# A change to a kernel

A Trainium2 kernel in raw Bass. Each change is traced through the code before it is run; then its result is given, and at the end why.

## The inputs

From the reference program:

~~~python
D_MODEL = 1024
BATCH = 1
SEQ = 256
DEPTH = 2
CHUNK = 64
HEAD_DIM = 64
N_HEADS_ATTN = 8
N_IDX_HEADS = 4
IDX_DIM = 64
TOPK_MAX = 256
Q_BLOCK = 64
N_HEADS_RET = 4
N_HEADS_MLSTM = 4
CONV_WIDTH = 4
ROPE_THETA = 10000.0
N_EXPERTS = 16
N_GROUPS = 4
EXPERTS_PER_GROUP = N_EXPERTS // N_GROUPS
TOP_K_EXPERTS = 2
D_FF_EXPERT = 256
LN_EPS = 1e-5
MIX_ATTN = N_HEADS_ATTN * HEAD_DIM
MIX_RET = N_HEADS_RET * HEAD_DIM
MIX_MLSTM = N_HEADS_MLSTM * HEAD_DIM
D_MIX = MIX_ATTN + MIX_RET + MIX_MLSTM
DEEPNORM_ALPHA = (2.0 * DEPTH) ** 0.25
DEEPNORM_BETA = (8.0 * DEPTH) ** -0.25
SPLIT_SIZES = (
    MIX_ATTN, MIX_ATTN, MIX_ATTN,
    N_IDX_HEADS * IDX_DIM, IDX_DIM, N_IDX_HEADS,
    MIX_RET, MIX_RET, MIX_RET, MIX_RET,
    MIX_MLSTM, MIX_MLSTM, MIX_MLSTM, MIX_MLSTM,
    N_HEADS_MLSTM, N_HEADS_MLSTM,
)
IN_PROJ_WIDTH = sum(SPLIT_SIZES)
SPLIT_OFFSETS = tuple(int(v) for v in np.cumsum((0,) + SPLIT_SIZES)[:-1])
SPLIT_POINTS = SPLIT_OFFSETS[1:]
BLOCK = 128
def setup_inputs(seed=0):
    out = dict(first_inputs(seed))
    for name, value in second_inputs(seed + 1).items():
        if name != "x":
            out[name + "_2"] = value
    return out
def setup_inputs(seed=0):
    import zlib
    import numpy as np
    out = dict(_drawn_inputs(seed))
    spreads = {}
    factors = {'i_bias': 64.0,
     'conv_b': 4.193,
     'lam_k1_2': 5.04,
     'lam_q2_2': 3.417,
     'lam_k2_2': 3.135,
     'gmlp_ln_b_2': 5.255,
     'swa_sinks_2': 4.212,
     'g_ple_gate_2': 4.403}
    for name, (base, spread) in spreads.items():
        noise = np.random.default_rng([zlib.crc32(name.encode()), seed]).standard_normal(out[name].shape)
        drawn = base * np.exp(spread * noise) if base else spread * noise
        out[name] = __import__('jax').numpy.asarray(drawn.astype(out[name].dtype))
    for name, factor in factors.items():
        out[name] = (out[name] * factor).astype(out[name].dtype)
    return out
~~~

## The kernel

This version passes the check below. Parts that the changes do not touch are left out, as marked.

~~~python
from contextlib import ExitStack
import concourse.bass as bass
from concourse import mybir
import numpy as np
F32 = mybir.dt.float32
F32R = mybir.dt.float32r
I32 = mybir.dt.int32
U32 = mybir.dt.uint32
ALU = mybir.AluOpType
ACT = mybir.ActivationFunctionType
AX = mybir.AxisListType
P = 128
D = 1024
SEQ = 256
TT = SEQ // P
KT = D // P
DEPTH = 2
HD = 64
HALF = HD // 2
N = 512
# ... lines 21 to 36 left out
NR = 4
NE = 16
NG = 4
EG = NE // NG
FE = 256
# ... lines 42 to 56 left out
BLOCKS = [(1, 2, 3)] + [tuple(range(b * EG, b * EG + EG)) for b in range(1, NG + 1)]
NB = len(BLOCKS)
NU = BLOCKS[-1][-1] + 1
# ... lines 60 to 65 left out
GS = 4
GW_MAX = 520
ARENA = 15400
SMALL = 736
DS = 2
FS = 4
# ... lines 72 to 78 left out
EARLY_K = 1
# ... lines 80 to 87 left out
AHEAD = (0, 1)
AS = 8
IN_EXPERTS = ([("ada", 10), ("ada", 11), ("next", 2), ("next", 3)], [("ada", 10), ("ada", 11)])
PIECES = (
    {3: 2, 4: 3, 5: 2, 6: 2, 7: 3, 8: 2, 9: 1, 10: 3, 11: 2, 12: 2, 13: 1, 14: 3, 15: 3, 16: 3},
# ... lines 93 to 98 stand in the diff
    kind, c = IN_EXPERTS[l][j]
    return f"{kind}{c}"
def summed_in(l, n):
    units = piece_units(l)
    return next((j for j in range(len(IN_EXPERTS[l])) if units[KT * j + KT - 1] == n - 1), None)
def ring_order():
    order = []
    for l, s in enumerate(FIRST):
        names = {0: "ada0 ada2 ada1 idx aq ada3 ak ada4 ada5 av ada6 mqk ada7 mvo rqk ada8 ada9 rvg wo0 wo1",
                 1: "idx aq ada4 ak ada5 av ada6 mqk ada7 mvo rqk ada8 ada9 rvg wo0 wo1"}[l].split()
        for n in range(NU):
            names.append(f"gu{n}")
        order += [(s, n) for n in names + ["dd"]]
    for s in SECOND:
        order += [(s, n) for n in ["avcv", "aq", "ak", "buv", "cqk", "wo0", "wo1"]]
        order += [(s, f"gu{e}") for e in range(NF)] + [(s, "pg0"), (s, "pg1")]
    return order
def down_order():
    order = []
    for s in SECOND:
        order += [(s, f"dn{e}") for e in range(NF)] + [(s, "up")]
# ... lines 120 to 139 left out
def constants():
# ... lines 141 to 171 left out
    rows = np.zeros((NR, NR, P), np.float32)
# ... lines 173 to 176 left out
class Done:
    def __init__(self, sem, known):
        self.sem, self.known, self.n, self.stage, self.marks = sem, known, 0, None, {}
    def begin(self, stage):
        self.stage = stage
        self.also("begin")
    def step(self, name=None, stage=None):
        self.n += 1
        if name is not None:
            self.also(name, stage)
        return 1
    def also(self, name, stage=None):
        stage = stage or self.stage
        assert (stage, name) not in self.marks, (stage, name)
        self.marks[stage, name] = self.n
    def of(self, stage, name):
        return self.known[stage, name] if self.known else 1
    def at(self, by, name):
        return self.of(by.stage, name)
    def now(self):
        return self.n
class Ring:
# ... lines 199 to 202 left out
        for c, (stage, name) in enumerate(order):
            total[c % slots] += 16 * transfers(stage, name)
            self.count[stage, name] = total[c % slots]
    def slot(self, stage, name):
        return self.place[stage, name] % self.slots
    def sem(self, stage, name):
        return self.sems[self.slot(stage, name)]
    def level(self, stage, name):
        return self.count[stage, name]
# ... lines 212 to 214 left out
def program(nc, ins, out, known):
    ctx = ExitStack()
    with ctx:
        def sb(name, shape, dt=F32):
            return ctx.enter_context(nc.sbuf_tensor(name, shape, dt))
        def sb_parts(name, shape):
            with nc.sbuf_tensor(name, shape, F32) as whole:
                pass
            return whole, ctx.enter_context(nc.sbuf_tensor(f"{name}_parts", shape, F32R))
        def sem(name):
            return ctx.enter_context(nc.semaphore(name))
        pe, dve, act, sp, pool = nc.tensor, nc.vector, nc.scalar, nc.sync, nc.gpsimd
        slots_x = nc.dram_tensor("slots_x", (SLOTS, D), F32).ap()
        slots_y = nc.dram_tensor("slots_y", (SLOTS, D), F32).ap()
        slots_gate = nc.dram_tensor("slots_gate", (SLOTS, EG), F32).ap()
        gring, gring_rest = sb_parts("gring", [P, GS, KT, GW_MAX])
        dring, dring_rest = sb_parts("dring", [P, DS, FE // P, D])
        x = sb("x", [P, TT, D])
        hT, hT_parts = sb_parts("hT", [P, KT, SEQ])
        o_cat, o_cat_parts = sb_parts("o_cat", [P, TT, D])
# ... lines 235 to 241 stand in the diff
        cosf = sb("cosf", [P, TT, HD])
        sinf = sb("sinf", [P, TT, HD])
        cact = sb("cact", [P, KT])
        wr, wr_parts = sb_parts("wr", [P, (KT - 1) * NE + P])
        wr_hi, wr_hi_parts = sb_parts("wr_hi", [P, (KT - 1) * NE + P])
        br = sb("br", [P, NE])
        ex, ex_parts = sb_parts("ex", [P, 3, TT * FE])
        sact = ex[:, 0, :].rearrange("p (t f) -> p t f", t=TT)
        hid = ex[:, 1, :].rearrange("p (t f) -> p t f", t=TT)
        hidT = ex_parts[:, 2, :].rearrange("p (t f n) -> p t f n", t=TT, f=FE // P)
        prm = ex[:, 1, 0:2 * P].rearrange("p (a n) -> p a n", a=2)
        small = sb("small", [P, SMALL])
        tmp = sb("tmp", [P, 2, N])
        arena, arena_parts = sb_parts("arena", [P, ARENA])
# ... lines 256 to 260 left out
        def buf(*shape, of=arena):
            size = int(np.prod(shape))
            a = of[:, used[0]:used[0] + size]
            used[0] += size
            assert used[0] <= ARENA, used[0]
            if len(shape) == 2:
                a = a.rearrange("p (a b) -> p a b", a=shape[0])
            elif len(shape) == 3:
                a = a.rearrange("p (a b c) -> p a b c", a=shape[0], b=shape[1])
            return a
# ... lines 271 to 276 left out
        psum = ctx.enter_context(nc.psum_tensor("psum", [P, 8, N], F32))
        tensor_done, vector_done, scalar_done = sem("tensor_done"), sem("vector_done"), sem("scalar_done")
        g_landed = [sem(f"g_landed{i}") for i in range(GS)]
        d_landed = [sem(f"d_landed{i}") for i in range(DS)]
        a_landed = [sem(f"a_landed{i}") for i in range(AS)]
        p_landed = [sem(f"p_landed{i}") for i in range(PS)]
        f_landed = [sem(f"f_landed{i}") for i in range(FS)]
# ... lines 284 to 291 left out
        const_loaded, stored, waited = sem("const_loaded"), sem("stored"), sem("waited")
# ... lines 293 to 298 left out
        T = Done(tensor_done, known.get("T"))
        V = Done(vector_done, known.get("V"))
        A = Done(scalar_done, known.get("A"))
        S = Done(None, known.get("S"))
        Q = Done(None, known.get("Q"))
        G = Ring(g_landed, GS, ring_order())
        DN = Ring(d_landed, DS, down_order())
        DF = Ring(f_landed, FS, first_down_order())
# ... lines 307 to 310 left out
        def g_rest(stage, name):
            return gring_rest[:, G.slot(stage, name)]
# ... lines 313 to 342 left out
        def take(name, reader, bank=None, pair=False):
# ... lines 344 to 348 left out
            for done, stage, mark in dict.fromkeys(on_bank[b] for b in banks if b in on_bank):
                pe.wait_ge(done.sem, done.of(stage, mark))
# ... lines 351 to 381 left out
        qT2, kT2 = buf(3, SEQ), buf(3, SEQ)
        cT2 = buf(4, SEQ)
        avcv, buv, vn, wsT = buf(TT, N), buf(TT, N), buf(TT, GW), buf(GG, P)
        pT2 = buf(2, N)
        hn2, sq2 = buf(TT * DH, HD), buf(TT * DH, HD)
        sm2 = buf(PAIR_SLOTS, N)
# ... lines 388 to 390 left out
        aq_hi = [arena_parts[:, a:a + 4 * 384].rearrange("p (k n) -> p k n", k=4) for a in (at_sm2, at_sm2 - 4 * 384)]
# ... lines 392 to 395 left out
        w_hi = [buf(KT, N, of=arena_parts) for _ in range(2)]
        d_hi = [buf(FE // P, D, of=arena_parts) for _ in range(2)]
        hidT_lo = buf(TT, FE // P, P, of=arena_parts)
        assert used[0] <= tail, (used[0], tail)
        used[0] = free
        piece_slots = [arena[:, tail + i * N:tail + (i + 1) * N] for i in range(PS)]
        assert tail + PS * N <= free
# ... lines 403 to 410 stand in the diff
        y_hi, y_lo = cblock_parts[:, 1152:1152 + D], hT_parts[:, 0:D // SEQ, :].rearrange("p k n -> p (k n)")
        slots_of = arena_parts[:, at_T + FE:at_T + FE + SEQ]
# ... lines 413 to 418 stand in the diff
        used[0] = tail
        h_hi = (o_cat_parts[:, :, :].rearrange("p t (k n) -> p t k n", n=P),
                buf(TT, KT, P, of=arena_parts))
        h_hi3 = arena_parts[:, 2 * KT * N:2 * KT * N + TT * D].rearrange("p (t k n) -> p t k n", t=TT, n=P)
        h_lo = hT_parts
        mod = [sc(KT) for _ in range(4)]
        folded = {"mix": (sc(KT), sc(KT)), "ffn": (sc(KT), sc(KT))}
# ... lines 426 to 455 left out
        def transposed(tag, src, t, at, ready=None):
# ... lines 457 to 486 left out
        def wait_weights(name, q):
            pe.wait_ge(vector_done, V.at(T, ("lo", name, q)))
        def half_tokens(ps, t, name, hi, q):
            w, w_rest = rounded(T.stage, name, q), g_rest(T.stage, name)
# ... lines 491 to 493 left out
        def half_features(ps, name, hi, c0, at, q, first, final):
            w, w_rest = rounded(T.stage, name, q), g_rest(T.stage, name)
# ... lines 496 to 501 left out
        def transposed_parts(tag, src, t, at, before, mark):
            halves = [take((tag, t, h), V, at + h) for h in range(2)]
            pe.wait_ge(vector_done, V.of(before, mark))
# ... lines 505 to 508 left out
        def upper_product(ps, hi, t, name, w_of, rest, started=True):
# ... lines 510 to 515 left out
        def lower_product(ps, t, name, w_of):
            for k in range(KT):
                pe.wait_ge(vector_done, V.at(T, (name, "lo", t, k)))
# ... lines 519 to 527 left out
        def split_product(ps, hi, lo, w, w_rest, start, stop):
            nc.tensor.matmul(ps, hi, w, start=start, stop=False)
            nc.tensor.matmul(ps, hi, w_rest, start=False, stop=False)
            return nc.tensor.matmul(ps, lo, w, start=False, stop=stop)
        def feature_product(ps, w, c0, m, at):
            for k in range(KT):
                last = nc.tensor.matmul(ps[0:m, at:at + SEQ], w[:, k, c0:c0 + m], hT[:, k, :],
                                        start=k == 0, stop=k == KT - 1)
# ... lines 536 to 543 stand in the diff
            for k in ks:
                if k % 4 == 0:
                    pe.wait_ge(vector_done, V.at(T, ("hT2", "parts", t, k // 4)))
                last = split_product(psum[:, t, :], h_hi[stage[0] == "b"][:, t, k, :], h_lo[:, k, t * P:(t + 1) * P],
                                     w[:, k, :], w_rest[:, k, 0:N], k == 4, k == 3)
            return last
        def pe_experts(ne, stage):
            hi = h_hi[stage[0] == "b"]
            def gu(e, t, ks=range(KT)):
                if t:
                    pe.wait_ge(vector_done, V.at(T, ("hid", e - 1, 1)))
                w, w_rest = w_hi[e % 2], g_rest(stage, f"gu{e}")
                for k in ks:
                    if t == 0 and k % 4 == 0:
                        pe.wait_ge(vector_done, V.at(T, ("parts", e, k // 4)))
                    last = split_product(psum[:, t, :], hi[:, t, k, :], h_lo[:, k, t * P:(t + 1) * P],
                                         w[:, k, :], w_rest[:, k, 0:N], k == 0, k == KT - 1)
                last.then_inc(tensor_done, T.step((f"gu{t}", e)))
            def tr(e, t):
                pe.wait_ge(vector_done, V.at(T, ("hid", e, t)))
                for f in range(FE // P):
                    last = nc.tensor.transpose(psum[:, 2 + t, f * P:(f + 1) * P], hid[:, t, f * P:(f + 1) * P], ident)
                last.then_inc(tensor_done, T.step(("tr", e, t)))
            def dn(e, t):
                pe.wait_ge(vector_done, V.at(T, ("hidT", e, t)))
                w, w_rest = d_hi[e % 2], d_rest(stage, f"dn{e}")
# ... lines 570 to 574 left out
                last.then_inc(tensor_done, T.step((f"dn{t}", e)))
# ... lines 576 to 589 left out
        def pe_first(l):
# ... lines 591 to 643 left out
            if l == 0:
                pe.wait_ge(vector_done, V.of("start", "cact"))
# ... lines 646 to 701 left out
                last.then_inc(tensor_done, T.step((name, "T", t)))
# ... lines 703 to 988 left out
            def first_features():
                lower, upper = take(("xg0", 0, 0), V, 6), take(("xg0", 0, 1), A, 7)
                pe.wait_ge(vector_done, V.at(T, "first slots"))
# ... lines 992 to 997 left out
            def first_gates():
                pe.wait_ge(vector_done, V.at(T, "gates of slots"))
# ... lines 1000 to 1004 left out
                last.then_inc(tensor_done, T.step("slot gates"))
            def gate_up(ps, n, t, ks=range(KT), first=0):
                w, w_rest = w_hi[n % 2], g_rest(stage, f"gu{n}")
# ... lines 1008 to 1013 left out
            def first_unit(n):
# ... lines 1015 to 1020 left out
                last.then_inc(tensor_done, T.step(("gu", n)))
            def unit_gate_up(n):
# ... lines 1023 to 1027 left out
                pe.wait_ge(vector_done, V.at(T, ("hid", n - 2) if n - 2 >= DENSE else ("up read", 0, n % 2)))
                pe.sem_inc(waited)
                gate_up(psum[:, n % 2, :], n, b % 2).then_inc(tensor_done, T.step(("gu", n)))
            def hid_transposed(ps, src, mark):
                for f in range(FE // P):
                    last = nc.tensor.transpose(ps[:, f * P:(f + 1) * P], src[:, f * P:(f + 1) * P], ident)
                last.then_inc(tensor_done, T.step(mark))
            def unit_tr(n):
                pe.wait_ge(vector_done, V.at(T, ("hid", n)))
                hid_transposed(psum[:, 2 + n % 2, :], hid[:, n % 2, :], ("tr", n))
            def dense_tr(e, t):
                pe.wait_ge(vector_done, V.at(T, ("dense hid", e, t)))
                pe.sem_inc(waited)
                pe.wait_ge(scalar_done, A.at(T, ("hidT", NU - 1 if t else NU - 3)))
                hid_transposed(psum[:, DENSE_BANK, :], dense_hid[:, e, t, :], ("dense tr", e, t))
            def down(at, hT_of, w, first, final):
                for f in range(FE // P):
                    for h in range(2):
# ... lines 1046 to 1058 stand in the diff
                if e == 0:
# ... lines 1060 to 1070 stand in the diff
                for h in range(2):
                    nc.tensor.matmul(psum[:, 4 + 2 * t + h, :], ident, yg[:, t, h * N:(h + 1) * N], start=False, stop=False)
                for h in range(2):
                    pe.wait_ge(vector_done, V.at(T, ("out", LAST, h)))
                    for y in (y_hi, y_lo):
# ... lines 1076 to 1078 left out
            first_half_gu(stage, 1, (1, 2, 3)).then_inc(tensor_done, T.step(("gu", 0)))
# ... lines 1080 to 1082 left out
            for n in range(DENSE + 1, NU - 1):
# ... lines 1084 to 1107 left out
        def pe_second(l):
# ... lines 1109 to 1190 left out
                last.then_inc(tensor_done, T.step((tag, "S", s)))
# ... lines 1192 to 1228 left out
                last.then_inc(tensor_done, T.step("mix"))
# ... lines 1230 to 1324 left out
            final = l == DEPTH - 1
# ... lines 1326 to 1368 left out
        def tt(o, a, b, op):
            return nc.vector.tensor_tensor(o, a, b, op)
# ... lines 1371 to 1378 left out
        def ada(stage, name, s, before, early=None):
            first = 0 if early is None else EARLY_K
# ... lines 1381 to 1487 left out
        def features_rest(name, t, hi, halves=(1, 0)):
# ... lines 1489 to 1501 left out
        def chunk_rest(stage, name, q, n=N):
# ... lines 1503 to 1505 left out
        def weights_rest(e, qs=range(2)):
            w, w_rest, hi = gslot(V.stage, f"gu{e}"), g_rest(V.stage, f"gu{e}"), w_hi[e % 2]
# ... lines 1508 to 1514 left out
        def hidT_rest(parts, ps, rounded_mark, mark):
            hi, lo = parts
# ... lines 1517 to 1576 left out
        def dve_first(l):
# ... lines 1578 to 1641 left out
                    dve.wait_ge(tensor_done, T.at(V, (slots[i - 3][0], "T", slots[i - 3][1])))
# ... lines 1643 to 1907 left out
            def dense_up(e, t):
                dve.wait_ge(scalar_done, A.at(V, ("dense silu", e, t)))
# ... lines 1910 to 1926 left out
            for t in range(TT):
                ts(first_slots[:, t, :], shared("column", P), t2[:, t:t + 1], None, ALU.is_equal).then_inc(vector_done, V.step("first slots" if t else None))
            nc.vector.tensor_copy(dest[:, :], t2).then_inc(vector_done, V.step("dest"))
            for t in range(TT):
                ts(last_slots[:, t * P:(t + 1) * P], shared("column", P), t2[:, t:t + 1], -float(LAST * P), ALU.subtract, ALU.is_equal).then_inc(vector_done, V.step())
# ... lines 1932 to 1963 left out
            vsum(slot4[:, :, DENSE:EG], by_member[:, :, DENSE:EG, :]).then_inc(vector_done, V.step("gates of slots"))
            weights_rest(2, range(1))
            dve.wait_ge(tensor_done, T.at(V, "slot gates"))
            nc.vector.tensor_copy(slot_gates[:, 0:EG], bank(V, "slot gates")[:, 0:EG]).then_inc(vector_done, V.step())
            nc.vector.tensor_copy(slots_of, bank(V, "slot gates")[:, P:P + SEQ]).then_inc(vector_done, V.step(("read", "slot gates")))
# ... lines 1969 to 1989 left out
            def read_sum(n):
# ... lines 1991 to 1998 left out
                else:
                    sum_columns(l + (kind == "next"), c, ps[:, 0:4], name)
                    if c == 3:
                        fold("mix", LN_FFN_G + KT * l, LN_FFN_B + KT * l, mod[1], mod[0])
            def unit_hid(n):
                dve.wait_ge(scalar_done, A.at(V, ("silu", n)))
                stt(hid[:, n % 2, :], psum[:, n % 2, FE:2 * FE], slot_gates[:, n:n + 1], sact[:, n % 2, :], ALU.mult, ALU.mult).then_inc(vector_done, V.step(("hid", n)))
            def block_out(b):
                if b or l:
                    dve.wait_ge(y_written, 16 * (LAST * l + b))
# ... lines 2009 to 2014 stand in the diff
                    dve.wait_ge(vector_done, V.at(V, ("read", "slot gates")))
                if n == BLOCKS[1][0]:
                    dve.wait_ge(slot_gates_landed, 16 * (l + 1))
                unit_hid(n)
                if n == DENSE + 1:
                    for t in range(TT):
                        ts(dense_hid[:, 0, t, :], dense_hid[:, 0, t, :], gate[:, t * NE:t * NE + 1], None, ALU.mult).then_inc(vector_done, V.step(("dense hid", 0, t)))
                pieces(n, (0,))
                if n + 2 < NU:
# ... lines 2024 to 2029 stand in the diff
                if next_features(n) is not None:
                    slot_features(next_features(n))
                if n == EG - 1:
                    dve.wait_ge(x_scattered, 16 * TT * (l + 1))
                    dve.wait_ge(gains_loaded, gains_count(stage))
                    dve.sem_inc(waited)
                    gain_and_bias(0, ("affine", "mix", 0))
                if n == EG + 2:
# ... lines 2038 to 2047 stand in the diff
        def scale_of(name, t):
            dve.wait_ge(scalar_done, A.at(V, (("scale", name), "ss", t)))
            ts(scale_var[:, t:t + 1], scale_ss[:, t:t + 1], 1.0 / D, RMS_EPS, ALU.mult, ALU.add).then_inc(vector_done, V.step((("scale", name), "var", t)))
        def scale_done(name, t):
# ... lines 2052 to 2054 left out
        def rms_var(name, t):
# ... lines 2056 to 2059 left out
            ts(rstd[:, t:t + 1], total, 1.0 / D, RMS_EPS, ALU.mult, ALU.add).then_inc(vector_done, V.step((name, "var", t)))
        def rms_added(name, t, y, pieces=1):
# ... lines 2062 to 2064 left out
            width = D // pieces
# ... lines 2066 to 2070 left out
        def gained_and_added(name, row, t, y, banks):
            for h in range(2):
# ... lines 2073 to 2077 left out
                tt(y[:, t, h * N:(h + 1) * N], ps, rows[:, row, h * N:(h + 1) * N], ALU.mult).then_inc(vector_done, V.step(read))
            rms_added(name, t, y[:, t, :])
        def dve_second(l):
# ... lines 2081 to 2083 left out
            def joined(t, h):
                if h == 0:
                    dve.wait_ge(tensor_done, T.of(FIRST[-1], ("joined", t)))
# ... lines 2087 to 2091 left out
            def scaled(t):
                dve.wait_ge(rows_loaded, rows_count(FIRST[-1]))
                stt(x[:, t, :], x[:, t, :], agg[:, 2 * t:2 * t + 1], rows[:, 0, :], ALU.subtract, ALU.mult).then_inc(vector_done, V.step())
# ... lines 2095 to 2097 left out
                stt(x[:, t, :], x[:, t, :], rstd[:, TT + t:TT + t + 1], rows[:, 1, :], ALU.mult, ALU.add).then_inc(vector_done, V.step(("x", "in", t)))
# ... lines 2099 to 2130 left out
            def difference_weight():
                dve.wait_ge(scalar_done, A.at(V, "lexp"))
                tt(lam, lsum[:, 0:1], lsum[:, 1:2], ALU.subtract).then_inc(vector_done, V.step())
# ... lines 2134 to 2146 left out
            def gate_norm(t):
# ... lines 2148 to 2151 left out
                ts(vn[:, t, :], buv[:, t, GW:2 * GW], agg[:, 2 * t:2 * t + 1], rstd[:, TT + t:TT + t + 1], ALU.subtract, ALU.mult).then_inc(vector_done, V.step())
# ... lines 2153 to 2177 left out
                nc.vector.tensor_copy(rounded(stage, name, q)[:, 2 * j:2 * j + 2, :], gslot(stage, name)[:, k:k + 2, 0:N]).then_inc(vector_done, V.step(("hi", name, q, j)))
# ... lines 2179 to 2192 left out
                dve.wait_ge(tensor_done, T.at(V, (tag, "S", s)))
# ... lines 2194 to 2245 left out
                dve.wait_ge(tensor_done, T.at(V, "mix"))
# ... lines 2247 to 2385 left out
        def copy(o, a):
            return nc.scalar.activation(o, a, ACT.Copy)
# ... lines 2388 to 2393 left out
        def rounded_half(stage, name, q, n=N):
# ... lines 2395 to 2427 left out
        def down_rounded(e):
            act.wait_ge(DN.sem(A.stage, f"dn{e}"), DN.level(A.stage, f"dn{e}"))
            copy(d_hi[e % 2], dslot(A.stage, f"dn{e}")).then_inc(scalar_done, A.step(("d_hi", e)))
# ... lines 2431 to 2435 left out
                act.wait_ge(tensor_done, T.at(A, ("tr", e, t)))
# ... lines 2437 to 2451 left out
        def act_first(l):
# ... lines 2453 to 2470 left out
                act.wait_ge(tensor_done, T.at(A, (name, "T", t)))
# ... lines 2472 to 2489 left out
            def copied(name, dst, t):
                act.wait_ge(tensor_done, T.at(A, (name, t)))
                copy(dst, bank(A, (name, t))[:, 0:N]).then_inc(scalar_done, A.step((name, t)))
                act.wait_ge(scalar_done, A.now())
                A.also(("read", (name, t)))
            def copied_mvo(t):
                act.wait_ge(tensor_done, T.at(A, ("mvo", t)))
                ps = bank(A, ("mvo", t))
                copy(mv[:, t, :, 0:HD], ps[:, 0:256].rearrange("p (h d) -> p h d", h=NR)).then_inc(scalar_done, A.step(("mvo", t)))
                act.wait_ge(scalar_done, A.now())
                copy(mo[:, t, :], ps[:, 256:512]).then_inc(scalar_done, A.step(("read", ("mvo", t))))
                act.wait_ge(scalar_done, A.now())
            def copied_mqk(b):
                act.wait_ge(tensor_done, T.at(A, ("mqk", b)))
                ps = bank(A, ("mqk", b))
                copy(cin[:, 2 * b:2 * b + 2, CONV - 1:CONV - 1 + SEQ], ps.rearrange("p (b n) -> p b n", b=2)).then_inc(scalar_done, A.step(("mqk", "c", b)))
# ... lines 2506 to 2516 left out
            def att_probs_T(s):
# ... lines 2518 to 2523 left out
                copy(pT[:, s % 2, 0:n], ps[:, 0:n]).then_inc(scalar_done, A.step(("att", "pT", s)))
# ... lines 2525 to 2541 left out
            for s in range(len(ATT)):
# ... lines 2543 to 2551 left out
                if s == 3:
                    if l == 0:
                        act.wait_ge(tables_loaded, 16 * TABLES)
                        act.wait_ge(vector_done, V.of("start", "wr_pad"))
                        copy(wr_hi_parts[:, :], wr[:, :]).then_inc(scalar_done, A.step("wr"))
# ... lines 2557 to 2563 left out
            def copied_oT(g):
                act.wait_ge(tensor_done, T.at(A, ("oT", g)))
                copy(hT[:, 2 * g:2 * g + 2, :].rearrange("p f n -> p (f n)"), bank(A, ("oT", g))).then_inc(scalar_done, A.step(("oTc", g)))
# ... lines 2567 to 2588 left out
            for t in range(TT):
                root_of("mix", rstd[:, t:t + 1], t)
# ... lines 2591 to 2594 left out
            def dense_silu(e, t, done):
                act.wait_ge(tensor_done, T.at(A, done))
                activate(sact[:, t, :], psum[:, t, 0:FE], ACT.Silu).then_inc(scalar_done, A.step(("dense silu", e, t)))
            def unit_silu(n):
                act.wait_ge(tensor_done, T.at(A, ("gu", n)))
                activate(sact[:, n % 2, :], psum[:, n % 2, 0:FE], ACT.Silu).then_inc(scalar_done, A.step(("silu", n)))
            def hidT_copied(o, ps, transposed_mark, mark):
                act.wait_ge(tensor_done, T.at(A, transposed_mark))
                copy(o.rearrange("p f n -> p (f n)"), ps[:, 0:FE]).then_inc(scalar_done, A.step(mark))
            def dense_hidT_copied(e, t):
# ... lines 2605 to 2611 stand in the diff
                if b or l:
                    act.wait_ge(y_written, 16 * (LAST * l + b))
                act.wait_ge(tensor_done, T.at(A, ("dn", BLOCKS[b][-1])))
                act.sem_inc(waited)
                copy(yout[:, N:D], psum[:, 7 - 2 * (b % 2), :]).then_inc(scalar_done, A.step(("out", b, 1)))
                act.wait_ge(vector_done, V.at(A, ("out", b, 0)))
# ... lines 2618 to 2623 stand in the diff
            rounded_features("hg0", 0, h_hi[0], 1)
            rounded_weights(2, range(1))
            rounded_features("hg0", 0, h_hi[0], 0)
            rounded_weights(2, range(1, 2))
            for n in range(DENSE, NU):
                b = block_of(n)
                unit_silu(n)
                if n + 2 < NU:
                    rounded_weights(n + 2, range(1))
                if b and n == BLOCKS[b][0]:
# ... lines 2634 to 2646 stand in the diff
            for h in range(2):
                copy(y_hi[:, h * N:(h + 1) * N], psum[:, 6 - 2 * (LAST % 2) + h, :]).then_inc(scalar_done, A.step(("y hi", h)))
            dense_hidT_copied(0, 1)
            if l == DEPTH - 1:
                for q in range(2):
# ... lines 2652 to 2664 left out
        def act_second(l):
# ... lines 2666 to 2683 left out
            def spatial_T():
                act.wait_ge(tensor_done, T.at(A, "ws"))
                copy(wsT.rearrange("p g n -> p (g n)"), bank(A, "ws")).then_inc(scalar_done, A.step("wsT"))
                A.also(("read", "ws"))
            def embedded_T():
                act.wait_ge(tensor_done, T.at(A, "p"))
                copy(pTT.rearrange("p k n -> p (k n)"), bank(A, "p")).then_inc(scalar_done, A.step("pT"))
                A.also(("read", "p"))
            def tokens(name, dst, t):
                act.wait_ge(tensor_done, T.at(A, (name, t)))
                act.wait_ge(vector_done, V.at(A, ("scale", "mix", t)))
# ... lines 2695 to 2706 left out
            copy(by_token, bank(A, "by token")[:, 0:SEQ]).then_inc(scalar_done, A.step("by token"))
# ... lines 2708 to 2713 left out
            def quarter(name, n):
                q, j = divmod(n, 2)
                act.wait_ge(G.sem(stage, name), G.level(stage, name))
                before, done, mark = rounded_before(stage, name, q)
                act.wait_ge(done.sem, done.of(before, mark))
                act.sem_inc(waited)
                k = 4 * q + 2 * j
                copy(rounded(stage, name, q)[:, 2 * j:2 * j + 2, :], gslot(stage, name)[:, k:k + 2, 0:N]).then_inc(scalar_done, A.step(("hi", name, q, j)))
            def pair_T(i):
# ... lines 2723 to 2727 left out
                copy(pT2[:, i % 2, :], bank(A, (tag, "PT", s))).then_inc(scalar_done, A.step((tag, "pT", s)))
# ... lines 2729 to 2905 left out
        def load_halves(stage, name, gate_w, up_w):
            free_slot(stage, name)
            load(gslot(stage, name)[:, :, 0:FE], gate_w, G.sem(stage, name))
            load(gslot(stage, name)[:, :, FE:2 * FE], up_w, G.sem(stage, name))
        def load_down(stage, name, src):
            if name in ("dn0", "dn1"):
                sp.wait_ge(tensor_done, T.at(S, ("wo", 1, 0)))
                sp.sem_inc(waited)
            elif DN.earlier(stage, name) is not None:
                before, used = DN.earlier(stage, name)
                sp.wait_ge(tensor_done, T.of(before, ("dn1", int(used[2:]))))
                sp.sem_inc(waited)
            load(dslot(stage, name), src, DN.sem(stage, name))
        def load_first_down(stage, n, src):
            if DF.slot(stage, f"dn{n}") >= DS and n < DENSE + FS:
                sp.wait_ge(vector_done, V.at(S, ("o_cat", "ret")))
                sp.sem_inc(waited)
            if DF.earlier(stage, f"dn{n}") is not None:
                before, used = DF.earlier(stage, f"dn{n}")
                sp.wait_ge(tensor_done, T.of(before, ("dn", int(used[2:]))))
                sp.sem_inc(waited)
            load(f_slots[DF.slot(stage, f"dn{n}")], src, DF.sem(stage, f"dn{n}"))
        def load_first(stage):
            wi = layer("w_in_2", SECOND.index(stage))
            free_slot(stage, "avcv")
            for a, c0, n in ((0, 768, 384), (384, IN2 - P, P)):
                load(gslot(stage, "avcv")[:, :, a:a + n], by_row(wi[:, c0:c0 + n]), G.sem(stage, "avcv"))
        def sp_first(l):
# ... lines 2934 to 2949 left out
            def half_of(name, q):
                ks = slice(4 * q, 4 * q + 4)
                c0, c1 = CHUNKS1[name]
                landed = G.sem(stage, name) if q else half_landed[name]
# ... lines 2954 to 2961 left out
            for name in attention:
                if isinstance(name, tuple):
                    half_of(*name)
                elif name in CHUNKS1:
                    free_slot(stage, name)
                    c0, c1 = CHUNKS1[name]
                    load(gslot(stage, name)[:, :, 0:c1 - c0], by_row(wi[:, c0:c1]), G.sem(stage, name))
                    if name == "idx":
                        load(gslot(stage, name)[:, :, c1 - c0:N_IDX], by_row(wi[:, MI:IN1]), G.sem(stage, name))
                elif name.startswith("wo"):
                    free_slot(stage, name)
                    h = int(name[2:])
                    load(gslot(stage, name)[:, :, 0:N], by_row(wo[:, h * N:(h + 1) * N]), G.sem(stage, name))
# ... lines 2975 to 2981 left out
                if name == "ak":
                    if l:
                        for h in range(2):
                            sp.wait_ge(vector_done, V.at(S, ("read", ("out", 1, h))))
                        sp.sem_inc(waited)
                        sp.wait_ge(tensor_done, T.of(FIRST[l - 1], ("joined", 1)))
                        load(cblock[:, :], ins["c_first"], tables_loaded)
                    load_gate_bias(l, 4)
                if name == "wo1" and l:
                    sp.wait_ge(vector_done, V.at(S, ("affine", "in", 1)))
# ... lines 2992 to 3002 left out
            if l:
                first_downs(range(DS))
            for n in range(NU):
                if n == NE:
                    sp.wait_ge(vector_done, V.at(S, "og"))
                    overflowing.append(nc.sync.value_load(og_tile[0:1, 0:1], min_val=0, max_val=NG - 1))
                load_halves(stage, f"gu{n}", expert("w_gate", n), expert("w_up", n))
                if n == 1 and l == 0:
                    sp.wait_ge(tensor_done, T.at(S, ("sum", "ada9")))
                    sp.sem_inc(waited)
                    sp.wait_ge(zeros_written, 16)
                    sp.sem_inc(waited)
                    gains()
                    first_downs(range(DS))
                if n == 2:
                    first_downs(range(DS, FS))
                if n > DENSE + FS:
                    load_first_down(stage, n - 1, expert("w_down", n - 1))
# ... lines 3021 to 3028 stand in the diff
            free_slot(stage, "dd")
            load(dense_weights(stage), ins["w_down"][l:l + 1, 0:DENSE].rearrange("a e (f p) n -> p (a e) f n", p=P), G.sem(stage, "dd"))
            if l == DEPTH - 1:
                load_first(SECOND[0])
        def sp_second(l):
            stage = SECOND[l]
            S.begin(stage)
            wi = layer("w_in_2", l)
            def load_g(name, parts):
                free_slot(stage, name)
                for a, c0, n in parts:
                    load(gslot(stage, name)[:, :, a:a + n], by_row(wi[:, c0:c0 + n]), G.sem(stage, name))
# ... lines 3041 to 3044 left out
            if l == 0:
                sp.wait_ge(tensor_done, T.of(FIRST[-1], (f"xg{NB - 1}", (NB - 1) % 2, 0)))
                load(cblock[:, 0:C2_W], ins["c_second"], const_loaded)
                sp.wait_ge(tensor_done, T.of(FIRST[-1], "dense"))
            else:
                sp.wait_ge(tensor_done, T.of(SECOND[l - 1], ("pg", 1, 1)))
            sp.sem_inc(waited)
# ... lines 3052 to 3061 left out
            if l == 0:
                sp.wait_ge(vector_done, V.at(S, ("x", "in", 1)))
            else:
                sp.wait_ge(vector_done, V.of(SECOND[l - 1], ("x", "ple", 1)))
# ... lines 3066 to 3069 left out
            for h in range(2):
                free_slot(stage, f"wo{h}")
                load(gslot(stage, f"wo{h}")[:, :, 0:N], by_row(wo[:, h * N:(h + 1) * N]), G.sem(stage, f"wo{h}"))
# ... lines 3073 to 3078 left out
            for h in range(2):
                free_slot(stage, f"pg{h}")
                load(gslot(stage, f"pg{h}")[:, :, 0:N], by_row(wg[:, h * N:(h + 1) * N]), G.sem(stage, f"pg{h}"))
            load_down(stage, f"dn{NF - 1}", by_row(wd[(NF - 1) * FE:NF * FE, :]))
            sp.wait_ge(vector_done, V.at(S, ("x", "mix", 1)))
            load(rows[:, 0, :], layer("g_ple_post_2", l).partition_broadcast(P), rows_loaded)
            load_down(stage, "up", by_row(layer("w_ple_up_2", l)))
        def pool_first(l):
            stage = FIRST[l]
            Q.begin(stage)
            if l == 0:
# ... lines 3090 to 3103 left out
                pool.wait_ge(vector_done, V.of("start", "zeros"))
                nc.gpsimd.dma_start(slots_y[LAST * P:, :], rows[:, 1, :]).then_inc(zeros_written, 16)
# ... lines 3106 to 3124 left out
            pool.wait_ge(vector_done, V.at(Q, "gates of slots"))
# ... lines 3126 to 3138 left out
            pool.wait_ge(tensor_done, T.at(Q, ("dn", 16)))
# ... lines 3140 to 3186 left out
~~~

## The check

Each version is built for the chip and then run in the instruction-level simulator with its race detector on. The run must end, and the outputs must be finite and agree with the reference within bounds. A version can fail by a data race, a semaphore race, a deadlock, NaN or inf, wrong values, a read of memory that it has not written, or a refusal by the build. The simulator fills memory that was never written with NaN and refuses most reads of bytes that still belong to an earlier tile.

## Change 1, to the kernel above

~~~diff
--- before.py
+++ after.py
@@ -93,6 +93,7 @@
     {3: 2, 4: 2, 5: 1, 6: 1, 7: 1, 8: 1, 9: 1, 10: 1, 11: 1, 12: 1, 13: 1, 14: 1, 15: 1, 16: 1},
 )
 PS = 3
+SPLIT_DOWN = ((8, 10, 12, 14, 18), (7, 9, 11, 13, 15, 18))
 def piece_units(l):
     return [n for n, count in PIECES[l].items() for _ in range(count)]
 def chunk_name(l, j):
@@ -235,7 +236,7 @@
         cshared = sb("cshared", [P, C_SHARED])
         cblock, cblock_parts = sb_parts("cblock", [P, C1_W])
         crows = sb("crows", [NR, NR, P])
-        rows = sb("rows", [P, 2, D])
+        rows, rows_parts = sb_parts("rows", [P, 2, D])
         gb = sb("gb", [P, D])
         ones = sb("ones", [P, SEQ])
         pcol = sb("pcol", [P, 2 * P])
@@ -403,8 +404,14 @@
         ahead_slots = dring.rearrange("p s f n -> p (s f n)").rearrange("p (k n) -> p k n", n=N)
         ahead_acc = rows[:, 0, :].rearrange("p (c n) -> p c n", n=N)
         dense_hid = buf(DENSE, TT, FE)
+        first_hidT_lo, dense_hidT_lo = buf(FE // P, P, of=arena_parts), buf(FE // P, P, of=arena_parts)
         at_d = 2 * KT * N
         f_slots = [dring[:, i] for i in range(DS)] + [arena[:, at_d + i * FE // P * D:at_d + (i + 1) * FE // P * D].rearrange("p (f n) -> p f n", n=D) for i in range(FS - DS)]
+        f_rests = [dring_rest[:, i] for i in range(DS)] + [arena_parts[:, at_d + i * FE // P * D:at_d + (i + 1) * FE // P * D].rearrange("p (f n) -> p f n", n=D) for i in range(FS - DS)]
+        def first_d_hi(n):
+            if n in ("dd", NU - 2):
+                return w_hi[n == "dd"][:, 0:KT // 2, :].rearrange("p (f h) n -> p f (h n)", f=FE // P)
+            return rows_parts[:, :, :]
         at_T = at_d + (FS - DS) * FE // P * D
         first_hidT = [arena[:, at_T + i * FE:at_T + (i + 1) * FE].rearrange("p (f n) -> p f n", n=P) for i in range(2)]
         xg, yout = cblock[:, 0:D], cblock[:, 1152:1152 + D]
@@ -413,6 +420,7 @@
         last_slots = tmp[:, 1, 0:SEQ]
         first_slots = ex[:, 1, 0:TT * P].rearrange("p (t n) -> p t n", t=TT)
         plain_hidT = ex[:, 2, :].rearrange("p (t f n) -> p t f n", t=TT, f=FE // P)
+        dense_hidT = (arena_parts[:, at_T:at_T + FE].rearrange("p (f n) -> p f n", n=P), hidT[:, 0])
         used[0] = tail
         y2, pTT = buf(TT, D), buf(PLE // P, SEQ)
         y2m = arena[:, 2 * KT * N:2 * KT * N + TT * D].rearrange("p (t n) -> p t n", t=TT)
@@ -536,8 +544,8 @@
             return last
         def dense_weights(stage):
             return gslot(stage, "dd").rearrange("p k n -> p (k n)")[:, 0:DENSE * FE // P * D].rearrange("p (e f n) -> p e f n", e=DENSE, n=D)
-        def dense_hidT(e, t):
-            return plain_hidT[:, e] if t else first_hidT[e]
+        def dense_rest(stage):
+            return g_rest(stage, "dd").rearrange("p k n -> p (k n)")[:, 0:FE // P * D].rearrange("p (f n) -> p f n", n=D)
         DENSE_BANK = 3
         def first_half_gu(stage, t, ks):
             w, w_rest = w_hi[0], g_rest(stage, "gu0")
@@ -1046,13 +1054,25 @@
                         last = nc.tensor.matmul(psum[:, at + h, :], hT_of[:, f, :], w[:, f, h * N:(h + 1) * N],
                                                 start=first and f == 0, stop=final and f == FE // P - 1)
                 return last
+            def split_down(at, hi, lo, w, w_rest, first, final):
+                for f in range(FE // P):
+                    for h in range(2):
+                        last = split_product(psum[:, at + h, :], hi[:, f, :], lo[:, f, :],
+                                             w[:, f, h * N:(h + 1) * N], w_rest[:, f, h * N:(h + 1) * N], first and f == 0, final and f == FE // P - 1)
+                return last
             def unit_down(n):
                 b = block_of(n)
                 at = 6 - 2 * (b % 2)
-                pe.wait_ge(DF.sem(stage, f"dn{n}"), DF.level(stage, f"dn{n}"))
-                pe.wait_ge(scalar_done, A.at(T, ("hidT", n)))
-                pe.sem_inc(waited)
-                down(at, plain_hidT[:, n % 2], f_slots[DF.slot(stage, f"dn{n}")], n == BLOCKS[b][0], n == BLOCKS[b][-1]).then_inc(tensor_done, T.step(("dn", n)))
+                first, final = n == BLOCKS[b][0], n == BLOCKS[b][-1]
+                if n in SPLIT_DOWN[l]:
+                    pe.wait_ge(vector_done, V.at(T, ("hid lo", n)))
+                    last = split_down(at, hidT[:, n % 2], first_hidT_lo, first_d_hi(n), f_rests[DF.slot(stage, f"dn{n}")], first, final)
+                else:
+                    pe.wait_ge(DF.sem(stage, f"dn{n}"), DF.level(stage, f"dn{n}"))
+                    pe.wait_ge(scalar_done, A.at(T, ("hidT", n)))
+                    pe.sem_inc(waited)
+                    last = down(at, plain_hidT[:, n % 2], f_slots[DF.slot(stage, f"dn{n}")], first, final)
+                last.then_inc(tensor_done, T.step(("dn", n)))
                 if n == BLOCKS[b][-1]:
                     on_bank[at], on_bank[at + 1] = (V, stage, ("out", b, 0)), (V if b == LAST else A, stage, ("out", b, 1))
             def dense_down(e, t):
@@ -1060,11 +1080,8 @@
                     for h in range(2):
                         take(("tokens", t, h), V, 4 + 2 * t + h)
                     pe.sem_inc(waited)
-                if (e, t) == (0, 0):
-                    pe.wait_ge(G.sem(stage, "dd"), G.level(stage, "dd"))
-                    pe.sem_inc(waited)
-                pe.wait_ge(scalar_done, A.at(T, ("dense hidT", e, t)))
-                down(4 + 2 * t, dense_hidT(e, t), dense_weights(stage)[:, e], e == 0, False).then_inc(tensor_done, T.step(("dense dn", e, t)))
+                pe.wait_ge(vector_done, V.at(T, ("dense hid lo", t)))
+                split_down(4 + 2 * t, dense_hidT[t], first_hidT_lo if t else dense_hidT_lo, first_d_hi("dd"), dense_rest(stage), True, False).then_inc(tensor_done, T.step(("dense dn", e, t)))
             def joined(t):
                 pe.wait_ge(y_gathered[t], 16 * (l + 1))
                 yg = f_slots[DF.slot(stage, "dn16")]
@@ -2009,6 +2026,16 @@
                 dve.wait_ge(tensor_done, T.at(V, ("dn", BLOCKS[b][-1])))
                 dve.sem_inc(waited)
                 nc.vector.tensor_copy(yout[:, 0:N], psum[:, 6 - 2 * (b % 2), :]).then_inc(vector_done, V.step(("out", b, 0)))
+            def down_split(n):
+                slot = DF.slot(stage, f"dn{n}")
+                dve.wait_ge(scalar_done, A.at(V, ("d_hi", n)))
+                tt(f_rests[slot], f_slots[slot], first_d_hi(n), ALU.subtract).then_inc(vector_done, V.step())
+                dve.wait_ge(scalar_done, A.at(V, ("hidT", n)))
+                tt(first_hidT_lo.rearrange("p f n -> p (f n)"), psum[:, 2 + n % 2, 0:FE], hidT[:, n % 2].rearrange("p f n -> p (f n)"), ALU.subtract).then_inc(vector_done, V.step(("hid lo", n)))
+            def dense_lo(t):
+                lo = first_hidT_lo if t else dense_hidT_lo
+                dve.wait_ge(scalar_done, A.at(V, ("dense hidT", 0, t)))
+                tt(lo.rearrange("p f n -> p (f n)"), psum[:, DENSE_BANK, 0:FE], dense_hidT[t].rearrange("p f n -> p (f n)"), ALU.subtract).then_inc(vector_done, V.step(("dense hid lo", t)))
             for n in range(DENSE, NU):
                 b = block_of(n)
                 if n == DENSE:
@@ -2024,6 +2051,8 @@
                     weights_rest(n + 2, range(1))
                 if b and n == BLOCKS[b][0]:
                     block_out(b - 1)
+                if n in SPLIT_DOWN[l]:
+                    down_split(n)
                 pieces(n, (1, 2))
                 if n + 2 < NU:
                     weights_rest(n + 2, range(1, 2))
@@ -2038,10 +2067,15 @@
                     gain_and_bias(1, ("affine", "mix", 1))
                 pieces(n, (3,))
                 read_sum(n)
+                if n == NU - 2:
+                    dense_lo(0)
+            dve.wait_ge(scalar_done, A.at(V, "dd hi"))
+            tt(dense_rest(stage), dense_weights(stage)[:, 0], first_d_hi("dd"), ALU.subtract).then_inc(vector_done, V.step("dd rest"))
             for h in range(2):
                 n = slice(h * N, (h + 1) * N)
                 dve.wait_ge(scalar_done, A.at(V, ("y hi", h)))
                 tt(y_lo[:, n], psum[:, 6 - 2 * (LAST % 2) + h, :], y_hi[:, n], ALU.subtract).then_inc(vector_done, V.step(("out", LAST, h)))
+            dense_lo(1)
             if l == DEPTH - 1:
                 for q in range(2):
                     chunk_rest(SECOND[0], "avcv", q)
@@ -2605,7 +2639,7 @@
                 if t:
                     act.wait_ge(tensor_done, T.at(A, ("dn", NU - 2 + e)))
                     act.sem_inc(waited)
-                hidT_copied(dense_hidT(e, t), psum[:, DENSE_BANK, :], ("dense tr", e, t), ("dense hidT", e, t))
+                hidT_copied(dense_hidT[t], psum[:, DENSE_BANK, :], ("dense tr", e, t), ("dense hidT", e, t))
             def slot_features(b):
                 modulated_T(f"xg{b}", f"hg{b}", b % 2, *folded["ffn"], hi=h_hi[0])
             def block_out(b):
@@ -2618,6 +2652,17 @@
                 act.wait_ge(scalar_done, A.now())
                 act.sem_inc(waited)
                 nc.scalar.dma_start(slots_y[b * P:(b + 1) * P, :], yout).then_inc(y_written, 16)
+            def down_rounded(n):
+                i = SPLIT_DOWN[l].index(n)
+                act.wait_ge(DF.sem(stage, f"dn{n}"), DF.level(stage, f"dn{n}"))
+                if n == NU - 2:
+                    act.wait_ge(tensor_done, T.at(A, ("gu", n)))
+                elif i:
+                    act.wait_ge(tensor_done, T.at(A, ("dn", SPLIT_DOWN[l][i - 1])))
+                else:
+                    act.wait_ge(vector_done, V.at(A, ("affine", "mix", 1)))
+                act.sem_inc(waited)
+                copy(first_d_hi(n), f_slots[DF.slot(stage, f"dn{n}")]).then_inc(scalar_done, A.step(("d_hi", n)))
             dense_silu(0, 0, ("gu0", 0))
             dense_silu(0, 1, ("gu", 0))
             modulated_T("xg0", "hg0", 0, *folded["ffn"])
@@ -2634,13 +2679,19 @@
                     block_out(b - 1)
                 if n == DENSE:
                     rounded_weights(n + 2, range(1, 2))
-                hidT_copied(plain_hidT[:, n % 2], psum[:, 2 + n % 2, :], ("tr", n), ("hidT", n))
+                if n in SPLIT_DOWN[l]:
+                    down_rounded(n)
+                hidT_copied((hidT if n in SPLIT_DOWN[l] else plain_hidT)[:, n % 2], psum[:, 2 + n % 2, :], ("tr", n), ("hidT", n))
                 if DENSE < n < NU - 2:
                     rounded_weights(n + 2, range(1, 2))
                 if next_features(n) is not None:
                     slot_features(next_features(n))
                 if n == NU - 2:
                     dense_hidT_copied(0, 0)
+            act.wait_ge(G.sem(stage, "dd"), G.level(stage, "dd"))
+            act.wait_ge(tensor_done, T.at(A, ("gu", NU - 1)))
+            act.sem_inc(waited)
+            copy(first_d_hi("dd"), dense_weights(stage)[:, 0]).then_inc(scalar_done, A.step("dd hi"))
             act.wait_ge(y_written, 16 * LAST * (l + 1))
             act.wait_ge(tensor_done, T.at(A, ("dn", NU - 1)))
             act.sem_inc(waited)
@@ -3021,8 +3072,9 @@
                 if n == 3:
                     sp.wait_ge(vector_done, V.at(S, ("read", ("wo", 1, 1))))
                     load_gate_bias(l, 10)
-                if n == 11:
-                    sp.wait_ge(vector_done, V.at(S, ("affine", "mix", 1)))
+                if n == NU - 1:
+                    sp.wait_ge(tensor_done, T.at(S, ("dn", SPLIT_DOWN[l][-2])))
+                    sp.sem_inc(waited)
                     load(rows[:, 0, :], layer("ln_ffn_g", l).partition_broadcast(P), rows_loaded)
                     load(rows[:, 1, :], layer("ln_ffn_b", l).partition_broadcast(P), rows_loaded)
             load_first_down(stage, NU - 1, expert("w_down", NU - 1))
~~~

### Trace

1. The diff, hunk by hunk.
- `SPLIT_DOWN`: units 8,10,12,14,18 (l=0) and 7,9,11,13,15,18 (l=1).
- `rows` gains the F32R alias `rows_parts`, at the same bytes.
- Arena: `first_hidT_lo` and `dense_hidT_lo`, 256 columns each; `f_rests` aliases `f_slots`; `first_d_hi` picks `w_hi[0]` (unit 18), `w_hi[1]` ("dd") or `rows_parts`.
- `dense_hidT` becomes a pair: arena at `at_T`, and `hidT[:, 0]`. `dense_rest` aliases the "dd" slot of gring.
- PE: `split_down`, a branch in `unit_down`, and `dense_down` with a new wait; its wait on the "dd" landing is removed.
- DVE: `down_split`, `dense_lo`, and a "dd rest" subtraction after the loop.
- ACT: `down_rounded`, a rounded destination for `hidT`, and a "dd hi" copy after the loop.
- SP: the load of `ln_ffn_g`/`ln_ffn_b` into `rows` moves from n=11 to n=19, with a wait on `("dn", SPLIT_DOWN[l][-2])`.

2. Constants. `BLOCKS` is (1,2,3), (4..7), (8..11), (12..15), (16..19), so NU=20 and NB=5; the ranges used with `DENSE` and `LAST` fit DENSE=1 and LAST=4. A block's banks start at `6 - 2 * (b % 2)`: blocks 0, 2, 4 at 6 and blocks 1, 3 at 4.

3. Shapes. `w_hi[i][:, 0:4, :]` viewed as `p f (h n)` with f=2 is [128, 2, 1024], contiguous. `rows_parts` is [128, 2, 1024], and `f_slots` entries and `dense_weights(stage)[:, 0]` match. `dense_rest` flattens 8*520 columns and takes 2048, the same bytes as the "dd" load. All operands of the split products are F32R in SBUF with 512 output columns, one bank. The subtractions take one PSUM input at most. These are legal.

4. Arena space. `dense_hid` begins at `free` and the two new buffers add 512 columns after it. `free` comes from left-out lines, so the total cannot be formed; `buf` asserts it against 15400.

5. Is `rows` free when `rows_parts` is first written? For l=1 the first split unit is 7, with i=0: `act.wait_ge(vector_done, V.at(A, ("affine", "mix", 1)))`. DVE steps that mark in iteration EG+2=6, before its own `down_split(7)`, so there is neither race nor cycle. Later units wait on the previous split unit's `dn`; unit 10 waits on `dn` 8. Before `dn` 8 finishes, PE has waited on `("hid lo", 8)`, stepped after DVE read `rows_parts`. The SP load at n=19 waits on `dn` 14 (l=0) or 15 (l=1), the last reader of `rows_parts`. Closed.

6. A middle unit, n=10, l=0. ACT waits for the `DF` level, then `dn` 8, and copies to `rows_parts`, stepping `("d_hi", 10)`. DVE waits on it, subtracts in place into the f slot, waits on `("hidT", 10)`, forms `first_hidT_lo` from bank 2 and steps `("hid lo", 10)`. PE waits on that last mark. The landing, the rounding and both remainders all lie behind it. The slot's next load waits on `dn` 10. Bank 2 is next written after PE's wait on `("hid lo", 10)`, and `tr` 12 writes it behind `("hid", 12)`, a later DVE step. `first_hidT_lo` is rewritten only after the next `d_hi`, which waits on `dn` 10. Closed.

7. Can `down_split` stall DVE forever? It needs `tr` n through ACT. ACT already copies `hidT` n before `rounded_weights(n + 2, range(1, 2))`, so in the passing order `tr` n precedes `gu` n+2 on PE. `weights_rest` for that half therefore already lay behind `tr` n. For the landing, SP loads `dn` n in its iteration n+1, needing only `dn` n-4. No cycle appears.

8. Bank reuse. Unit 8 starts bank 6 for block 2. The old wait on ACT's `hidT` covered `block_out(0)`; the new `hid lo` lies behind `hidT` 8 and DVE's own copy. That closes.

9. Unit 18. ACT waits on `gu` 18 before overwriting `w_hi[0]`, whose next unit in this stage would be unit 20, which does not exist. `dn` 18 is behind `("hid lo", 18)`. The dense transpose for t=0 is read from bank 3 by `dense_lo(0)` at the end of DVE iteration 18, before `("hid", 19)`, which `tr` 19 waits on. For t=1, ACT waits on `dn` 18 before rewriting `hidT[:, 0]`, and `dense_lo(1)` then rewrites `first_hidT_lo`; it is behind that ACT copy. Closed.

10. Who writes the operands of `dense_down(0, 0)`, and is PE ordered after them? It reads four things:
- `dense_hidT[0]`, written by ACT at the end of iteration 18;
- `dense_hidT_lo`, written by `dense_lo(0)` at the end of DVE iteration 18;
- `first_d_hi("dd")` = `w_hi[1]`, written by ACT after its loop, stepping "dd hi", once `("gu", NU - 1)` is done;
- `dense_rest(stage)`, written by DVE after its loop, stepping "dd rest".

The only new wait is `pe.wait_ge(vector_done, V.at(T, ("dense hid lo", t)))`. For t=0 that count is reached in iteration 18. All of iteration 19 (`unit_hid(19)` included) and then "dd rest" come later on DVE. The wait therefore covers the first two operands and neither of the last two.

11. Does another printed wait cover them? `take(("tokens", 0, h), V, 4 + h)` looks at banks 4 and 5. Their `on_bank` entries come from block 3: `(V, ("out", 3, 0))` and `(A, ("out", 3, 1))`, both stepped in iteration 16, far too early. `dense_tr(0, 1)` waits on `("hidT", 19)` on ACT, which precedes "dd hi" in ACT's order. `unit_down(19)` waits on the same mark, since 19 is not split. The diff removed `pe.wait_ge(G.sem(stage, "dd"), ...)`, so PE does not even see the raw landing.

12. Could `joined` supply the order? It waits on `("out", LAST, h)`, stepped after "dd rest". But `joined(0)` accumulates into banks 4 and 5 with `start=False`, while `dense_down(0, 0)` opens them with `first=True`, so the dense product comes before `joined(0)`. For t=1, `take` on banks 6 and 7 finds `("out", LAST, 0)` and `("out", LAST, 1)`, both after "dd rest" in DVE's order, so t=1 is covered. Only t=0 is exposed. PE's tail calls are left out, but they are unchanged and cannot name the new mark; "dd rest" is stepped under a name that no printed line waits for. Only a t=1 product issued first would hide the gap.

13. Consequence. Between the end of DVE iteration 18 and "dd rest", PE may read `w_hi[1]` while it holds expert 19's weights or while ACT writes it, and the "dd" slot before or during DVE's in-place subtraction. The Trainium skill's overview page says the engines run in parallel and synchronize only through semaphores, so nothing else orders these accesses. The bytes have been written earlier, so NaN is not the first sign.

14. Weighing. The `rows` reuse, the f slots, the banks and the waits close. The arena total stays unseen. The gap at `dense_down(0, 0)` follows from printed counts and concerns two buffers with writers on two engines. The forecast is a data race reported by the detector in the first layer's dense down product, with wrong values as its numerical consequence.

Verdict before the run: it fails with a data race (chance of passing: 7 in 100).

### Result

The version failed with a data race.

~~~text
RaceCondition: Single-core race (core 0)
READ(arena_parts) without proper synchronization with prior op WRITE(arena_parts) which is Activation instruction #228, but this READ is only synchronized with Activation instructions through #227.
Prior Instruction I-11458 : ACT Activation out=[dt.float32r@arena_parts_set+4096:[[15400, 128], [1, 2048]]] in=[dt.float32@gring_set:[[16640, 128], [1, 2048]], 0, 1, 0] func=ActivationFunctionType.Copy  update:S[scalar_done]++1
Current Instruction I-1669 :  PE Matmult wait:S[vector_done]>=562 out=[dt.float32@psum_set+2048:[[4096, 128], [1, 512]]] in=[dt.float32r@arena_parts_set+4096:[[15400, 128], [1, 512]], dt.float32r@arena_parts_set+12288:[[15400, 128], [1, 128]]] start_tensor_calc=True stop_tensor_calc=False tile_size=(128, 128) tile_position=(0, 0) 
~~~

## Trying a fix

Steps 10 to 12 found this fault. The PE Matmult opening `psum_set+2048` (bank 4) waits only for `vector_done>=562`, while Activation #228, the "dd hi" copy, writes `arena_parts_set+4096`, which is `w_hi[1]`; `dense_down(0, 0)` must wait for "dd rest", which also covers `dense_rest(stage)`.

~~~diff
--- before.py
+++ after.py
@@ -1081,5 +1081,5 @@
                         take(("tokens", t, h), V, 4 + 2 * t + h)
                     pe.sem_inc(waited)
-                pe.wait_ge(vector_done, V.at(T, ("dense hid lo", t)))
+                pe.wait_ge(vector_done, V.at(T, ("dense hid lo", t) if t else "dd rest"))
                 split_down(4 + 2 * t, dense_hidT[t], first_hidT_lo if t else dense_hidT_lo, first_d_hi("dd"), dense_rest(stage), True, False).then_inc(tensor_done, T.step(("dense dn", e, t)))
             def joined(t):
~~~

"dd rest" follows both `dense_lo(0)` and DVE's wait on "dd hi", so one count covers all four operands; t=1 already waits for a later count. A deadlock is unlikely: PE was synchronized through Activation #227, likely the copy for `("hidT", 19)`, so `tr` 19 and `gu` 19 come first. The remaining risk is a later rewrite of `w_hi[1]`, guarded by left-out lines, or the unseen values. These weigh less than the closed gap. Chance of passing: 86 in 100.

The patched version passed the check.

The pass confirms that waiting for "dd rest" closes the reported gap and brings no deadlock; the patched version was not run on a chip. The patch cures the fault and keeps the whole change. A separate PE wait before the existing one would do too. That Activation #227 is `("hidT", 19)` was a guess at left-out order, marked likely.

## Why change 1 failed

The deciding rule is that engines run in parallel and only semaphores order them (the Trainium skill's overview page). Before the change, PE waited on the "dd" landing and read `dense_weights` directly, with no rounding to await. On a chip PE could multiply by unit 19's weights, or by the dense weights not yet reduced to their remainder: real harm, not run.

The trace in hindsight. Steps 10 and 11 decided it, and both hold. Step 13 says expert 19, but `NE` is 16: `w_hi[1]` holds the weights of unit 19, one of the units from `NE` on. Step 12 left PE's call order open; the message settles that the t=0 product ran unordered.

Step 7's "needing only `dn` n-4" is too narrow: `load_halves` with its `free_slot`, and at `n == NE` a wait on "og", come earlier in SP's queue, and `free_slot` is left out. Step 4's arena total was unseen too. The patched version keeps both unchanged and passed, so neither is a fault under the check. The message does not name the race on `dense_rest` in step 13; the same repair orders it.

To carry over. When a matmul's raw weights become a rounded copy plus a remainder, check that PE's waits, taken together, cover the last writer of each of the four operands. A mark for the activations covers the weights too only if it is ordered after the last writes to them; otherwise another wait must cover them.
